# A change to a kernel

A Trainium2 kernel in Tile for eight cores. Each change is traced through the code before it is run; then its result is given, and at the end why.

## The inputs

From the reference program:

~~~python
D_MODEL = 1024
BATCH = 1
SEQ = 512
DEPTH = 1
N_ATTN_HEADS = 8
HEAD_DIM = 64
ATTN_WIDTH = N_ATTN_HEADS * HEAD_DIM
MOBA_BLOCK = 256
MOBA_TOPK = 3
MOBA_Q_BLOCK = 64
N_SGU_GROUPS = 8
SGU_GROUP_DIM = 64
SGU_WIDTH = N_SGU_GROUPS * SGU_GROUP_DIM
SGU_CHUNK = 128
D_FF = 2816
CONV_WIDTH = 3
N_MOD = 6
EPS = 1e-6
IN_WIDTH = 3 * ATTN_WIDTH + 2 * SGU_WIDTH + 2 * D_MODEL
kernel_name = 'hybrid_moba_gmlp_convffn_adaln'
_drawn_inputs = setup_float32
def setup_float32(seed: int = 0) -> dict:
    key = jax.random.key(0)
    ks = jax.random.split(key, 18)
    def nrm(k, shape, scale):
        return jax.random.normal(k, shape, jnp.float32) * scale
    L = DEPTH
    return {
        'x': nrm(ks[0], (BATCH, SEQ, D_MODEL), 1.0),
        'c': nrm(ks[1], (BATCH, D_MODEL), 1.0),
        'w_mod': nrm(ks[2], (L, D_MODEL, N_MOD * D_MODEL), 0.5 * D_MODEL ** -0.5),
        'b_mod': nrm(ks[3], (L, N_MOD * D_MODEL), 0.02),
        'g_mix': 1.0 + nrm(ks[4], (L, D_MODEL), 0.05),
        'w_in': nrm(ks[5], (L, D_MODEL, IN_WIDTH), D_MODEL ** -0.5),
        'g_sgu': 1.0 + nrm(ks[6], (L, SGU_WIDTH), 0.05),
        'w_sgu_s': nrm(ks[7], (L, N_SGU_GROUPS, SGU_CHUNK, SGU_CHUNK), SGU_CHUNK ** -0.5),
        'b_sgu_s': 1.0 + nrm(ks[8], (L, N_SGU_GROUPS, SGU_CHUNK), 0.1),
        'w_attn_br': nrm(ks[9], (L, ATTN_WIDTH, D_MODEL), ATTN_WIDTH ** -0.5),
        'w_sgu_br': nrm(ks[10], (L, SGU_WIDTH, D_MODEL), SGU_WIDTH ** -0.5),
        'w_out': nrm(ks[11], (L, D_MODEL, D_MODEL), D_MODEL ** -0.5),
        'g_ffn': 1.0 + nrm(ks[12], (L, D_MODEL), 0.05),
        'w_up': nrm(ks[13], (L, D_MODEL, 2 * D_FF), D_MODEL ** -0.5),
        'w_conv': nrm(ks[14], (L, CONV_WIDTH, 2 * D_FF), CONV_WIDTH ** -0.5),
        'b_conv': nrm(ks[15], (L, 2 * D_FF), 0.02),
        'w_down': nrm(ks[16], (L, D_FF, D_MODEL), D_FF ** -0.5),
        'g_final': 1.0 + nrm(ks[17], (D_MODEL,), 0.05),
    }
def setup_float32(seed=0):
    import zlib
    import numpy as np
    out = dict(_drawn_inputs(seed))
    spreads = {}
    factors = {'b_mod': 2.904,
     'g_mix': 6.102,
     'g_sgu': 8.0,
     'b_sgu_s': 5.113,
     'g_ffn': 4.069,
     'b_conv': 8.0}
    for name, (base, spread) in spreads.items():
        noise = np.random.default_rng([zlib.crc32(name.encode()), seed]).standard_normal(out[name].shape)
        drawn = base * np.exp(spread * noise) if base else spread * noise
        out[name] = jnp.asarray(drawn.astype(out[name].dtype))
    for name, factor in factors.items():
        out[name] = (out[name] * factor).astype(out[name].dtype)
    return out
def setup_inputs():
    return {k: jnp.asarray(v).astype(jnp.bfloat16) for k, v in setup_float32(0).items()}
~~~

## The kernel

This version passes the check below. Lines that stand in the diff are not repeated here, as marked.

~~~python
import concourse.bass as bass
from concourse.libnrt import PhysicalAddress, get_dma_mask_from_physical, logical_to_physical_core_id
from concourse import mybir
BF = mybir.dt.bfloat16
F32 = mybir.dt.float32
ACT = mybir.ActivationFunctionType
ALU = mybir.AluOpType
AX = mybir.AxisListType
SEQ8 = ("core_a", "core_b", "hbm")
EPS = 1e-6
NEG = -1e30
SYNC = mybir.DependencyInfo(mybir.DependencyClass.Sync, mybir.DependencyReason.DATA)
BLK = [(0, 128), (128, 128), (256, 96)]
def input_shard_spec():
    return {
        "x": (None, SEQ8, None),
# ... lines 17 to 22 stand in the diff
    }
def kernel(tc, ins, outs):
    nc = tc.nc
    V, S, G, T, P = nc.vector, nc.scalar, nc.gpsimd, nc.tensor, nc.sync
    x, c, w_mod, b_mod, g_mix = ins["x"], ins["c"], ins["w_mod"], ins["b_mod"], ins["g_mix"]
    w_in, g_sgu, w_sgu, b_sgu = ins["w_in"], ins["g_sgu"], ins["w_sgu_s"], ins["b_sgu_s"]
    w_ab, w_sb, w_out, g_ffn = ins["w_attn_br"], ins["w_sgu_br"], ins["w_out"], ins["g_ffn"]
    w_up, w_conv, b_conv, w_down, g_fin = ins["w_up"], ins["w_conv"], ins["b_conv"], ins["w_down"], ins["g_final"]
    out = outs[0]
# ... lines 32 to 42 stand in the diff
        tc.add_manual_dep(load.ins, inst.ins.name, SYNC, reason="keep the DMA queues free for the exchange")
        return load
    c_sb = sb([128, 1], BF, "c_sb")
    x_sb = sb([64, 1024], BF, "x_sb")
    wmod = sb([128, 6144], BF, "wmod")
    vec_sb = sb([48, 128], BF, "vec_sb")
    gmx_sb = sb([8, 128], BF, "gmx_sb")
    gff_sb = sb([8, 128], BF, "gff_sb")
    win = sb([128, 8, 576], BF, "win")
    P.dma_start(out=x_sb[:], in_=x[0, :, :])
    S.dma_start(out=c_sb[:], in_=c[0, :].rearrange("(p o) -> p o", o=1))
    S.preload_act_table(ACT.Abs_reciprocal_sqrt)
    P.dma_start(out=wmod[:, 0:2048], in_=w_mod[0, :, 0:2048])
    S.dma_start(out=vec_sb[:], in_=b_mod[0, :].rearrange("(j p) -> j p", p=128))
    pid = nc.sync.partition_id()
    def load_win(dst, col, n):
        return P.dma_start(out=win[:, :, dst:dst + n],
                           in_=w_in[0, :, bass.ds(pid * n + col, n)].rearrange("(c p) n -> p c n", p=128))
    load_win(0, 0, 64)
    load_win(64, 512, 64)
    P.dma_start(out=gmx_sb[:], in_=g_mix[0, :].rearrange("(j p) -> j p", p=128))
    idf = sb([128, 128], F32, "idf")
    idb = sb([128, 128], BF, "idb")
    ones = sb([128, 128], BF, "ones")
# ... lines 67 to 72 stand in the diff
    vaug = sb([128, 4, 65], BF, "vaug")
    m16 = sb([128, 16], F32, "m16")
    esel = sb([128, 2, 32], BF, "esel")
    pair = sb([128, 128], F32, "pair")
    G.memset(idf[:], 0.0)
    G.affine_select(out=idf[:], in_=idf[:], compare_op=ALU.not_equal, fill=1.0, base=0, pattern=[[-1, 128]], channel_multiplier=1)
    V.memset(zer[:], 0.0)
    V.memset(ones[:], 1.0)
    V.memset(mhalf[:], -0.5)
    V.memset(epsT[:], EPS)
    G.memset(mskN[:], 0.0)
# ... lines 84 to 89 stand in the diff
            T.matmul(pwm[:], lhsT=zer[:, 0:128], rhs=zer[:], start=True, stop=True, skip_group_check=True)
    modA_s = sb([128, 16], F32, "modA_s"); modA_d = sb([128, 8, 16], F32, "modA_d")
    modM_s = sb([128, 8], F32, "modM_s"); modM_d = sb([128, 8, 8], F32, "modM_d")
    modF_s = sb([128, 16], F32, "modF_s"); modF_d = sb([128, 8, 16], F32, "modF_d")
    modG_s = sb([1, 1024], BF, "modG_s"); modG_d = sb([8, 1024], BF, "modG_d")
# ... lines 95 to 102 stand in the diff
    y_d = [sb([128, 1024], BF, f"y_d{i}") for i in range(4)]
    o_s = [sb([128, 256], BF, f"o_s{i}") for i in range(2)]
    o_d = [sb([128, 8, 256], BF, f"o_d{i}") for i in range(2)]
# ... lines 106 to 113 stand in the diff
        inc = cc.remote_dma_broadcast_einops(d, s, remote_sem=sem, repeat=pat)
        cc.wait_inc(sem, inc, acquire=[d])
    def a2a(d, s, pat="R p (S s) -> S p R s"):
        sem = cc.sems[nsem[0]]; nsem[0] += 1
        inc = cc.remote_dma_broadcast_einops(d, s, remote_sem=sem, rearrange=pat)
        cc.wait_inc(sem, inc, acquire=[d])
    sqx = sb([64, 1024], BF, "sqx"); ssx = sb([64, 2], F32, "ssx"); rsx = sb([64, 1], F32, "rsx")
    tnh = sb([128, 1], F32, "tnh"); chalf = sb([128, 1], F32, "chalf"); cact = sb([128, 1], BF, "cact")
    warm(9)
    V.tensor_scalar(chalf[:], c_sb[:], 0.5, None, ALU.mult)
    V.scalar_tensor_tensor(sqx[:, 512:1024], x_sb[:, 512:1024], 1.0 / 1024, x_sb[:, 512:1024], ALU.mult, ALU.mult, accum_out=ssx[:, 1:2])
    S.activation(sqx[:, 0:512], x_sb[:, 0:512], ACT.Square, scale=1.0 / 32, accum_out=ssx[:, 0:1])
    ssq = sb([64, 1], F32, "ssq")
    V.tensor_tensor(ssq[:], ssx[:, 0:1], ssx[:, 1:2], ALU.add)
    V.tensor_copy(idb[:], idf[:])
    S.activation(rsx[:], ssq[:], ACT.Abs_reciprocal_sqrt, bias=epsT[0:64])
# ... lines 130 to 137 stand in the diff
        return pm
    vec = sb([128, 56], F32, "vec")
    b8 = sb([128, 48], F32, "b8")
    vt = ps(BF)
    T.transpose(vt[:, 0:48], vec_sb[:], idb[0:48, 0:48])
    pt = [ps(BF) for _ in range(2)]
    for h in range(2):
        V.tensor_scalar(xn[:, 512 * h:512 * h + 512], x_sb[:, 512 * h:512 * h + 512], rsx[:], None, ALU.mult)
        for k in range(4):
            kk = 4 * h + k
            T.transpose(pt[h][:, k * 64:k * 64 + 64], xn[:, kk * 128:kk * 128 + 128], idb[0:64, 0:64])
    warm(2)
    V.tensor_copy(xn_s[0][:], pt[0][:, 0:256])
    last_xn = V.tensor_copy(xn_s[1][:], pt[1][:, 0:256])
    V.scalar_tensor_tensor(cact[:], tnh[:], 1.0, chalf[:], ALU.add, ALU.mult)
    V.tensor_copy(vec[:, 0:48], vt[:, 0:48])
    V.tensor_scalar(b8[:], vec[:, 0:48], 0.125, None, ALU.mult)
    pmA = mod_mm(0, 16)
    last_modA = V.tensor_tensor(modA_s[:], pmA[:, 0:16], b8[:, 0:16], ALU.add)
    gather(xn_d[0][:], xn_s[0][:])
    gather(modA_d[:], modA_s[:])
# ... lines 159 to 174 stand in the diff
    P.dma_start(out=wsg[:], in_=w_sgu[0, 0, :, :])
    P.dma_start(out=bsg[:], in_=b_sgu[0, 0, :].rearrange("(p o) -> p o", o=1))
# ... lines 177 to 188 stand in the diff
    pg1 = ps(BF)
    T.transpose(pg1[:, 0:8], gmx_sb[:], idb[0:8, 0:8])
    V.tensor_copy(vec[:, 48:56], pg1[:, 0:8])
    xT = sb([128, 8, 64], F32, "xT")
    S.activation(xT[:].rearrange("p a b -> p (a b)"), pt2[:, 0:512], ACT.Copy)
    V.memset(qT[64:128, :], 0.0)
    V.memset(kT[64:128, :], 0.0)
    V.memset(vaug[:], 1.0)
    V.tensor_reduce(mA[:], modA_d[:].rearrange("p r f -> p f r"), AX.X, ALU.add)
    A1 = sb([128, 8], F32, "A1")
    V.scalar_tensor_tensor(A1[:], mA[:, 8:16], 1.0, vec[:, 48:56], ALU.add, ALU.mult)
    hT = sb([128, 8, 512], BF, "hT")
    for k in range(8):
        xnv = xn_d[k // 4][:].rearrange("p r (c s) -> p c r s", c=4)[:, k % 4]
        hk = hT[:, k].rearrange("p (r s) -> p r s", r=8)
        if k in (2, 5):
            S.activation(hk, xnv, ACT.Identity, scale=A1[:, k:k + 1], bias=mA[:, k:k + 1])
# ... lines 206 to 212 stand in the diff
    S.activation(qT[0:64, :], pq[0:64, :], ACT.Copy, scale=0.125)
    V.tensor_copy(kT[0:64, :], pk[64:128, :])
    def nat(p, t, w, c0, n, st):
        for k in range(8):
            T.matmul(p[:, w:w + n], lhsT=hT[:, k, t * 128:t * 128 + 128], rhs=win[:, k, c0:c0 + n],
                     start=(k == 0 and st), stop=(k == 7), skip_group_check=True)
    gvu = sb([128, 4, 128], F32, "gvu")
# ... lines 220 to 313 stand in the diff
    V.tensor_reduce(pair[:, 0:32], idf[:].rearrange("p (r i) -> p i r", i=32), AX.X, ALU.add)
    for u in range(2):
        V.tensor_copy(esel[:, u, 16 * u:16 * u + 16], m16[:])
    for u in range(1, 4):
# ... lines 318 to 378 stand in the diff
    for h, hs in enumerate(halves):
# ... lines 380 to 398 stand in the diff
    for h in range(2):
        T.matmul(pgb[h][:], lhsT=ones[0:8, :], rhs=modG_d[:, 512 * h:512 * h + 512], start=True, stop=True)
    warm(5)
    rs2 = sb([128, 64], F32, "rs2")
    S.activation(rs2[:], pss[:, 0:64], ACT.Abs_reciprocal_sqrt, scale=1.0 / 1024, bias=epsT[:])
    S.preload_act_table(ACT.Silu)
    h2t = sb([128, 8, 64], F32, "h2t")
    for qd in range(4):
        hs = slice(2 * qd, 2 * qd + 2)
        if qd % 2 == 0:
            V.tensor_tensor(x2A[:, halves[qd // 2]], x2[:, halves[qd // 2]], bc4(A2, halves[qd // 2]), ALU.mult)
        V.tensor_tensor(h2t[:, hs], x2A[:, hs], rs2[:].unsqueeze(1).broadcast_to([128, 2, 64]), ALU.mult)
        last_h2 = V.tensor_tensor(h2_s[qd][:].rearrange("p (c s) -> p c s", c=2), h2t[:, hs],
                                  bc4(mF, hs), ALU.add)
        gather(h2_d[qd][:], h2_s[qd][:])
    gate(P.dma_start(out=wdn[:, 0:2], in_=w_down[0, 0:256, :].rearrange("(b p) n -> p b n", p=128)), last_h2)
# ... lines 415 to 422 stand in the diff
        n = BLK[b][1]
        V.tensor_tensor(wdg[0:n, b], wdn[0:n, b], gbc[0:n], ALU.mult)
    hv = [h2_d[h][:].rearrange("p r (c s) -> p c r s", c=2) for h in range(4)]
    ff = [sb([128, 512], BF, f"ff{b}") for b in range(3)]
    ta = [[sb([128, 512], F32, f"t{b}{g}") for g in range(2)] for b in range(2)]
    sl = [sb([128, 512], F32, f"sl{b}") for b in range(2)]
    def up(pu, b, g, ks):
        o, n = BLK[b]
        for k in ks:
            T.matmul(pu[0:n], lhsT=wup[:, k, 352 * g + o:352 * g + o + n], rhs=hv[k // 2][:, k % 2], start=(k == 0), stop=(k == 7))
    def conv(pu, b, g):
        o, n = BLK[b]
        tt = ta[b % 2][g]
        w = lambda i: cvT[0:n, b, 4 * g + i:4 * g + i + 1]
        S.activation(tt[0:n], pu[0:n], ACT.Identity, scale=w(2), bias=w(3))
        V.scalar_tensor_tensor(tt[0:n, 1:], pu[0:n, 0:511], w(1), tt[0:n, 1:], ALU.mult, ALU.add)
        V.scalar_tensor_tensor(tt[0:n, 2:], pu[0:n, 0:510], w(0), tt[0:n, 2:], ALU.mult, ALU.add)
    def glu(b):
        n = BLK[b][1]
        S.activation(sl[b % 2][0:n], ta[b % 2][0][0:n], ACT.Silu)
        rows = lambda a: a.rearrange("p (r t i) -> p r t i", t=4, i=16)
        (V if b == 2 else G).tensor_tensor(ff[b][0:n].rearrange("p (t r i) -> p r t i", t=4, i=16), rows(sl[b % 2][0:n]), rows(ta[b % 2][1][0:n]), ALU.mult)
    for b in range(3):
        pus = [ps() for _ in range(2)]
        if b == 0:
            for qd in range(4):
                for g in range(2):
                    up(pus[g], b, g, (2 * qd, 2 * qd + 1))
        for g in range(2):
            if b:
                up(pus[g], b, g, range(8))
            conv(pus[g], b, g)
            if g == 1 - b // 2:
                fold_gate(b)
        glu(b)
    S.preload_act_table(ACT.Abs_reciprocal_sqrt)
    def down(py, t, h, bs):
        for b in bs:
            n = BLK[b][1]
            T.matmul(py[:], lhsT=ff[b][0:n, 128 * t:128 * t + 128],
                     rhs=wdg[0:n, b, 512 * h:512 * h + 512], start=(b == 0), stop=(b == 2))
    order = [(t, h) for t in range(4) for h in range(2)]
    pys = {}
    for t, h in order[0:6]:
        pys[t, h] = ps()
        down(pys[t, h], t, h, (0, 1))
    pF = []
    def residual(a):
        pF.append(ps())
        for cb in range(8):
            hp = 32 * (cb // 2)
            T.matmul(pF[a][hp:hp + 32, (cb % 2) * 128:(cb % 2) * 128 + 128], lhsT=x2[:, cb, 32 * a:32 * a + 32], rhs=idf[:],
                     start=(cb % 2 == 0), stop=False, skip_group_check=True)
    residual(0)
    for t, h in order:
        if (t, h) not in pys:
            pys[t, h] = ps()
            down(pys[t, h], t, h, (0, 1))
        down(pys[t, h], t, h, (2,))
        dst = y_s[t][:, 512 * h:512 * h + 512]
        if h:
            V.tensor_copy(dst, pys[t, h][:])
        else:
            S.activation(dst, pys[t, h][:], ACT.Copy)
        if h:
            a2a(y_d[t][:], y_s[t][:], "R (S i) f -> S (R i) f")
    rs3 = [sb([128, 1], F32, f"rs3{a}") for a in range(2)]
    ss3 = [sb([128, 1], F32, f"ss3{a}") for a in range(2)]
    sq3 = sb([128, 256], BF, "sq3")
    residual(1)
    for a in range(2):
        for u in range(2):
            for q in range(4):
                T.matmul(pF[a][32 * q:32 * q + 32, 0:256], lhsT=esel[:, u], rhs=y_d[2 * a + u][:, 256 * q:256 * q + 256],
                         start=False, stop=(u == 1), skip_group_check=True)
        S.activation(sq3[:], pF[a][:, 0:256], ACT.Square, accum_out=ss3[a][:])
        pz = ps()
        T.matmul(pz[:, 0:1], lhsT=pair[:], rhs=ss3[a][:], start=True, stop=True)
        S.activation(rs3[a][:], pz[:, 0:1], ACT.Abs_reciprocal_sqrt, scale=1.0 / 1024, bias=epsT[:])
        V.scalar_tensor_tensor(o_s[a][:], pF[a][:, 0:256], rs3[a][:], gfb[:], ALU.mult, ALU.mult)
    def route(arm, a, b):
        base = arm.logical - arm.logical % 8
        src, dst = (logical_to_physical_core_id(base + q, arm.node_id_4) for q in (a, b))
        mask = get_dma_mask_from_physical(src, dst)
        return PhysicalAddress.from_phys(dst, node_id=arm.node_id_4), mask, bin(mask).count("1")
    osem = cc.sems[nsem[0]:nsem[0] + 2]
    for arm in tc.SwitchCoreId([E.Pool], n=128):
        r = arm.logical % 8
        to, mask, _ = route(arm, r, 0)
        for j in range(2):
            cc.remote_dma(o_d[j][:, r], o_s[j][:], remote_sem=osem[j], pid=to.pnc, routing_id=to.rid, dma_engine_mask=mask)
        if r == 0:
            total = sum(route(arm, q, 0)[2] for q in range(8))
            for j in range(2):
                cc.wait_inc(osem[j], total, acquire=[o_d[j][:]])
    ov = out[0].rearrange("(r a s) (q n) -> a q s r n", r=8, a=2, q=4)
    for a in range(2):
        for q in range(4):
            (P if q % 2 else S).dma_start(out=ov[a, q], in_=o_d[a][32 * q:32 * q + 32])
    es.close()
~~~

## The check

Each version is built for the chip and then run in the instruction-level simulator with its race detector on. The run must end, and the outputs must be finite and agree with the reference within bounds. A version can fail by a data race, a semaphore race, a deadlock, NaN or inf, wrong values, a read of memory that it has not written, or a refusal by the build. The simulator fills memory that was never written with NaN and refuses most reads of bytes that still belong to an earlier tile. Tile gives a tile its slot at its first write; tiles of one tag take their slots in the order in which the code first writes them, while other ready work may be reordered; a deadlock over slots is found when the kernel is built.

## Change 1, to the kernel above

~~~diff
--- before.py
+++ after.py
@@ -17,6 +17,9 @@
         "c": (None, SEQ8),
         "w_mod": (None, SEQ8, None),
         "w_down": (None, SEQ8, None),
+        "w_attn_br": (None, None, SEQ8),
+        "w_sgu_br": (None, None, SEQ8),
+        "w_out": (None, SEQ8, None),
         "g_sgu": (None, SEQ8),
         "w_sgu_s": (None, SEQ8, None, None),
         "b_sgu_s": (None, SEQ8, None),
@@ -32,11 +35,15 @@
     from contextlib import ExitStack
     es = ExitStack()
     cp = es.enter_context(tc.sbuf_pool(name="cp", bufs=1))
-    psp = es.enter_context(tc.psum_pool(name="psp", bufs=8))
+    psp = es.enter_context(tc.psum_pool(name="psp", bufs=1))
     def sb(shape, dt, name):
         return cp.tile(shape, dt, name=name)
-    def ps(dt=F32, name="mm"):
-        return psp.tile([128, 512 if dt == F32 else 1024], dt, name=name, tag="mm")
+    bank = [0]
+    order8 = (5, 6, 2, 4, 3, 0, 1, 7)
+    def ps(dt=F32, b=None):
+        if b is None:
+            b = order8[bank[0] % 8]; bank[0] += 1
+        return psp.tile([128, 512 if dt == F32 else 1024], dt, name=f"ps{b}", tag=f"b{b}")
     E = mybir.EngineType
     es.enter_context(tc.manual_schedule(engines={E.PE, E.Activation, E.DVE, E.SP, E.Pool}))
     def gate(load, inst):
@@ -67,6 +74,7 @@
     zer = sb([128, 512], BF, "zer")
     mskN = sb([128, 128], BF, "mskN")
     mskT = sb([128, 128], BF, "mskT")
+    tri = sb([128, 128], BF, "tri")
     mhalf = sb([128, 4], F32, "mhalf")
     epsT = sb([128, 1], F32, "epsT")
     qT = sb([128, 512], BF, "qT"); kT = sb([128, 512], BF, "kT")
@@ -84,6 +92,8 @@
     G.affine_select(out=mskN[:], in_=mskN[:], compare_op=ALU.is_ge, fill=NEG, base=0, pattern=[[-1, 128]], channel_multiplier=1)
     G.memset(mskT[:], 0.0)
     G.affine_select(out=mskT[:], in_=mskT[:], compare_op=ALU.is_ge, fill=NEG, base=0, pattern=[[1, 128]], channel_multiplier=-1)
+    G.memset(tri[:], 1.0)
+    G.affine_select(out=tri[:], in_=tri[:], compare_op=ALU.is_ge, fill=0.0, base=0, pattern=[[1, 128]], channel_multiplier=-1)
     def warm(n):
         pwm = ps()
         for _ in range(n):
@@ -95,8 +105,11 @@
     xn_s = [sb([128, 256], BF, f"xn_s{i}") for i in range(2)]
     xn_d = [sb([128, 8, 256], BF, f"xn_d{i}") for i in range(2)]
     ss_s = sb([128, 4], F32, "ss_s"); ss_d = sb([128, 8, 4], F32, "ss_d")
-    gt_s = sb([128, 2, 512], BF, "gt_s"); gt_d = sb([128, 8, 2, 64], BF, "gt_d")
-    at_s = sb([128, 512], BF, "at_s"); at_d = sb([128, 8, 64], BF, "at_d")
+    gt_s = sb([128, 2, 512], BF, "gt_s")
+    at_s = [sb([128, 256], BF, f"at_s{i}") for i in range(2)]
+    at_d = [sb([128, 8, 256], BF, f"at_d{i}") for i in range(2)]
+    z_s = [sb([128, 1024], BF, f"z_s{i}") for i in range(4)]
+    z_d = [sb([128, 1024], BF, f"z_d{i}") for i in range(4)]
     h2_s = [sb([128, 128], BF, f"h2_s{i}") for i in range(4)]
     h2_d = [sb([128, 8, 128], BF, f"h2_d{i}") for i in range(4)]
     y_s = [sb([128, 1024], BF, f"y_s{i}") for i in range(4)]
@@ -106,8 +119,8 @@
     for t in o_d:
         V.memset(t[:], 0.0)
     cc = es.enter_context(tc.collective(
-        replica_groups=[list(range(8))], sems=19,
-        shared_outs=[t[:] for t in (modA_d, modM_d, modF_d, modG_d, *xn_d, ss_d, gt_d, at_d, *h2_d, *y_d, *o_d)]))
+        replica_groups=[list(range(8))], sems=23,
+        shared_outs=[t[:] for t in (modA_d, modM_d, modF_d, modG_d, *xn_d, ss_d, *at_d, *z_d, *h2_d, *y_d, *o_d)]))
     nsem = [0]
     def gather(d, s, pat="R p f -> S p R f"):
         sem = cc.sems[nsem[0]]; nsem[0] += 1
@@ -130,8 +143,8 @@
     S.preload_act_table(ACT.Gelu_apprx_tanh)
     S.activation(tnh[:], c_sb[:], ACT.Tanh, scale=0.5)
     xn = sb([64, 1024], BF, "xn")
-    def mod_mm(j0, n):
-        pm = ps()
+    def mod_mm(j0, n, pm=None):
+        pm = pm or ps()
         for j in range(n):
             T.matmul(pm[:, j:j + 1], lhsT=wmod[:, (j0 + j) * 128:(j0 + j + 1) * 128], rhs=cact[:],
                      start=(j == 0), stop=True, skip_group_check=True)
@@ -159,16 +172,14 @@
     gather(xn_d[1][:], xn_s[1][:])
     mA = sb([128, 16], F32, "mA")
     mM = sb([128, 8], F32, "mM"); mF = sb([128, 16], F32, "mF")
-    wbr = sb([128, 8, 1024], BF, "wbr")
-    wo = sb([128, 8, 1024], BF, "wo")
-    def load_wbr(i, q):
-        p0, w = ((0, w_ab), (64, w_sb))[i]
-        return P.dma_start(out=wbr[p0:p0 + 64, :, 512 * q:512 * q + 512],
-                           in_=w[0, :, 512 * q:512 * q + 512].rearrange("(r p) n -> p r n", p=64))
+    wbr = sb([128, 8, 128], BF, "wbr")
+    wo = sb([128, 1024], BF, "wo")
+    cv = sb([8, 352], BF, "cv")
     gate(load_win(128, 2048, 64), last_modA)
     load_win(192, 1536, 64)
     load_win(256, 1024, 64)
-    load_win(320, 2560, 256)
+    load_win(320, 2560, 128)
+    load_win(448, 3584, 128)
     wsg = sb([128, 128], BF, "wsg")
     bsg = sb([128, 1], BF, "bsg")
     gsg = sb([128, 64], BF, "gsg")
@@ -177,12 +188,15 @@
     P.dma_start(out=gsg[:], in_=g_sgu[0:1, :].broadcast_to([128, 64]))
     P.dma_start(out=gff_sb[:], in_=g_ffn[0, :].rearrange("(j p) -> j p", p=128))
     load_mod = lambda j0, n: P.dma_start(out=wmod[:, 128 * j0:128 * (j0 + n)], in_=w_mod[0, :, 128 * j0:128 * (j0 + n)])
+    for h in range(2):
+        P.dma_start(out=cv[4 * h:4 * h + 3, :], in_=w_conv[0, :, bass.ds(pid * 352 + 2816 * h, 352)])
+        P.dma_start(out=cv[4 * h + 3:4 * h + 4, :], in_=b_conv[0:1, bass.ds(pid * 352 + 2816 * h, 352)])
+    for i, w in enumerate((w_ab, w_sb)):
+        P.dma_start(out=wbr[64 * i:64 * i + 64], in_=w[0, :, :].rearrange("(r p) n -> p r n", p=64))
+    P.dma_start(out=wo[:], in_=w_out[0, :, :])
     load_mod(16, 8)
-    load_wbr(0, 0)
-    load_mod(40, 8)
     bgf = sb([1, 1024], BF, "bgf")
     eighth = sb([1, 1], BF, "eighth")
-    P.dma_start(out=bgf[:], in_=b_mod[0:1, 5120:6144])
     pt2 = ps(BF)
     for k in range(8):
         T.transpose(pt2[:, k * 64:k * 64 + 64], x_sb[:, k * 128:k * 128 + 128], idb[0:64, 0:64])
@@ -206,7 +220,7 @@
         else:
             V.tensor_scalar(hk, xnv, A1[:, k:k + 1], mA[:, k:k + 1], ALU.mult, ALU.add)
     warm(7)
-    pq = ps(); pk = ps()
+    pq = ps(b=0); pk = ps(b=1)
     for i, k in enumerate((0, 1, 2, 3, 4, 6, 5, 7)):
         T.matmul(pq[0:64, :], lhsT=win[:, k, 0:64], rhs=hT[:, k], start=(i == 0), stop=(i == 7))
         T.matmul(pk[64:128, :], lhsT=win[:, k, 64:128], rhs=hT[:, k], start=(i == 0), stop=(i == 7))
@@ -220,94 +234,121 @@
     sqv = sb([128, 4, 64], F32, "sqv")
     negm = sb([128, 4], F32, "negm")
     dg = sb([128, 512], BF, "dg")
-    pv = [ps() for _ in range(2)]
-    for t in range(2):
-        nat(pv[0], t, t * 128, 128, 128, t == 0)
-    pS = {}
-    for i in (3, 2, 1, 0):
-        pS[i] = ps()
-        n = (i + 1) * 128
-        T.matmul(pS[i][:, 0:n], lhsT=qT[:, i * 128:n], rhs=kT[:, 0:n], start=True, stop=False, skip_group_check=True)
-        T.matmul(pS[i][:, i * 128:n], lhsT=idb[:], rhs=mskN[:], start=False, stop=True, skip_group_check=True)
-    for t in range(2, 4):
-        nat(pv[1], t, (t - 2) * 128, 128, 128, t == 2)
-    for i in (3, 2, 1, 0):
-        V.tensor_reduce(negm[:, i:i + 1], pS[i][:, 0:(i + 1) * 128], AX.X, ALU.max, negate=True)
-    S.activation(gvu[:, 0:2], pv[0][:, 0:256].rearrange("p (t n) -> p t n", t=2), ACT.Gelu_apprx_tanh)
-    for i in (3, 2):
-        S.activation(dg[:, i * 128:i * 128 + 128], idb[:], ACT.Copy, scale=negm[:, i:i + 1])
-    S.activation(gvu[:, 2:4], pv[1][:, 0:256].rearrange("p (t n) -> p t n", t=2), ACT.Gelu_apprx_tanh)
-    S.preload_act_table(ACT.Exp)
-    for i in (1, 0):
-        V.tensor_scalar(dg[:, i * 128:i * 128 + 128], idb[:], negm[:, i:i + 1], None, ALU.mult)
-    for t in range(4):
-        last_ss = V.scalar_tensor_tensor(sqv[:, t], gvu[:, t, 0:64], 1.0, gvu[:, t, 0:64], ALU.mult, ALU.mult, accum_out=ss_s[:, t:t + 1])
-    gather(ss_d[:], ss_s[:])
     wsgT = sb([128, 128], BF, "wsgT")
     gff = sb([128, 8], F32, "gff")
-    pw = ps(BF)
+    cvT = sb([128, 3, 8], F32, "cvT")
+    PT = [sb([128, 384], BF, "PT0"), sb([128, 4, 256], BF, "PT1")]
+    ssr = sb([128, 4], F32, "ssr"); rsv = sb([128, 4], F32, "rsv")
+    vsn = sb([128, 4, 64], BF, "vsn")
+    comb = sb([128, 4, 128], BF, "comb")
+    rec = sb([128, 4, 1], F32, "rec")
+    def score(i, b):
+        p = ps(b=b)
+        n = (i + 1) * 128
+        T.matmul(p[:, 0:n], lhsT=qT[:, i * 128:n], rhs=kT[:, 0:n], start=True, stop=False, skip_group_check=True)
+        T.matmul(p[:, i * 128:n], lhsT=idb[:], rhs=mskN[:], start=False, stop=True, skip_group_check=True)
+        return p
+    def row_max(i, p):
+        V.tensor_reduce(negm[:, i:i + 1], p[:, 0:(i + 1) * 128], AX.X, ALU.max, negate=True)
+    def diag(i):
+        V.tensor_scalar(dg[:, i * 128:i * 128 + 128], idb[:], negm[:, i:i + 1], None, ALU.mult)
+    def square(t):
+        return V.scalar_tensor_tensor(sqv[:, t], gvu[:, t, 0:64], 1.0, gvu[:, t, 0:64], ALU.mult, ALU.mult, accum_out=ss_s[:, t:t + 1])
+    def score_T(p, o, kt, c0, first):
+        c0 = max(c0, kt * 128)
+        n = (256 if c0 < 256 else 512) - c0
+        T.matmul(p[:, o:o + n], lhsT=kT[:, kt * 128:kt * 128 + 128], rhs=qT[:, c0:c0 + n], start=first, stop=False, skip_group_check=True)
+        T.matmul(p[:, o:o + n], lhsT=ones[:], rhs=dg[:, c0:c0 + n], start=False, stop=kt * 128 < c0, skip_group_check=True)
+        if c0 == kt * 128:
+            T.matmul(p[:, o:o + 128], lhsT=idb[:], rhs=mskT[:], start=False, stop=True, skip_group_check=True)
+    pv = [ps(b=2), ps(b=5)]
+    pS = {}
+    for u in range(2):
+        for t in range(2):
+            nat(pv[u], 2 * u + t, t * 128, 128, 128, t == 0)
+        for i, b in (((1, 3), (0, 4)), ((3, 6), (2, 7)))[u]:
+            pS[i] = score(i, b)
+    for u in range(2):
+        S.activation(gvu[:, 2 * u:2 * u + 2], pv[u][:, 0:256].rearrange("p (t n) -> p t n", t=2), ACT.Gelu_apprx_tanh)
+    S.preload_act_table(ACT.Exp)
+    row_max(1, pS[1]); row_max(0, pS[0])
+    diag(1); diag(0)
+    for t in range(4):
+        last_ss = square(t)
+    gather(ss_d[:], ss_s[:])
+    row_max(3, pS[3]); row_max(2, pS[2])
+    diag(3); diag(2)
+    pT0 = ps(b=3)
+    score_T(pT0, 0, 0, 0, True)
+    score_T(pT0, 256, 1, 0, False)
+    S.activation(PT[0][:], pT0[:, 0:384], ACT.Exp)
+    pvv = ps(b=0)
+    for t in range(4):
+        nat(pvv, t, t * 64, 256, 64, t == 0)
+    V.tensor_copy(vaug[:, :, 0:64], pvv[:, 0:256].rearrange("p (t n) -> p t n", t=4))
+    pw = ps(BF, b=1)
     T.transpose(pw[:, 0:128], wsg[:], idb[:])
     T.transpose(pw[:, 128:136], gff_sb[:], idb[0:8, 0:8])
-    V.tensor_copy(wsgT[:], pw[:, 0:128])
+    for b, (o, n) in enumerate(BLK):
+        T.transpose(pw[0:n, 136 + b * 8:144 + b * 8], cv[:, o:o + n], idb[0:8, 0:8])
+    V.tensor_tensor(wsgT[:], pw[:, 0:128], tri[:], ALU.mult)
     V.tensor_copy(gff[:], pw[:, 128:136])
-    pg = [ps() for _ in range(2)]
+    V.tensor_copy(cvT[:, 0:2].rearrange("p b f -> p (b f)"), pw[:, 136:152])
+    V.tensor_copy(cvT[0:96, 2], pw[0:96, 152:160])
+    pg = [ps(b=2), ps(b=4)]
     def gate_mm(g, ks):
         for k in ks:
             T.matmul(pg[g][:], lhsT=win[:, k, 320 + 128 * g:448 + 128 * g], rhs=hT[:, k], start=(k == 0), stop=(k == 7))
-    pmM = mod_mm(16, 8)
-    V.tensor_tensor(modM_s[:], pmM[:, 0:8], b8[:, 16:24], ALU.add)
-    gather(modM_d[:], modM_s[:])
-    G.affine_select(out=wsgT[:], in_=wsgT[:], compare_op=ALU.is_ge, fill=0.0, base=0, pattern=[[1, 128]], channel_multiplier=-1)
     gate_mm(0, range(0, 2))
-    PT = sb([128, 4, 512], BF, "PT")
-    for kt in (3, 2, 1, 0):
-        o = kt * 128
-        pT = ps()
-        T.matmul(pT[:, o:512], lhsT=kT[:, o:o + 128], rhs=qT[:, o:512], start=True, stop=False, skip_group_check=True)
-        T.matmul(pT[:, o:512], lhsT=ones[:], rhs=dg[:, o:512], start=False, stop=False, skip_group_check=True)
-        T.matmul(pT[:, o:o + 128], lhsT=idb[:], rhs=mskT[:], start=False, stop=True, skip_group_check=True)
-        S.activation(PT[:, kt, o:512], pT[:, o:512], ACT.Exp)
-    pvv = ps()
-    for t in range(4):
-        nat(pvv, t, t * 64, 256, 64, t == 0)
-    ssr = sb([128, 4], F32, "ssr"); rsv = sb([128, 4], F32, "rsv")
+    pT1 = [ps(b=5), ps(b=6)]
+    for kt in range(4):
+        score_T(pT1[kt // 2], 256 * (kt % 2), kt, 256, kt % 2 == 0)
+    S.activation(PT[1][:, 0:2].rearrange("p a b -> p (a b)"), pT1[0][:], ACT.Exp)
+    S.activation(PT[1][:, 2:4].rearrange("p a b -> p (a b)")[:, 0:384], pT1[1][:, 0:384], ACT.Exp)
     V.tensor_reduce(ssr[:], ss_d[:].rearrange("p r f -> p f r"), AX.X, ALU.add)
     V.tensor_scalar(ssr[:], ssr[:], 1.0 / 512, EPS, ALU.mult, ALU.add)
     G.tensor_tensor(rsv[:], ssr[:], mhalf[:], ALU.pow)
-    vsn = sb([128, 4, 64], BF, "vsn")
-    for t in range(4):
-        V.scalar_tensor_tensor(vsn[:, t], gvu[:, t, 0:64], rsv[:, t:t + 1], gsg[:], ALU.mult, ALU.mult)
-    S.activation(vaug[:, :, 0:64], pvv[:, 0:256].rearrange("p (t n) -> p t n", t=4), ACT.Copy)
-    gate_mm(0, range(2, 3))
-    gate(load_wbr(1, 0), last_ss)
-    load_wbr(0, 1)
-    load_wbr(1, 1)
-    comb = sb([128, 4, 128], BF, "comb")
-    po = ps()
-    for i in range(4):
-        for kt in range(i + 1):
-            T.matmul(po[:, i * 65:i * 65 + 65], lhsT=PT[:, kt, i * 128:i * 128 + 128], rhs=vaug[:, kt],
-                     start=(i == 0 and kt == 0), stop=(kt == i), skip_group_check=True)
-    pov = po[:, 0:260].rearrange("p (t n) -> p t n", t=4)
-    rec = sb([128, 4, 1], F32, "rec")
-    V.reciprocal(rec[:], pov[:, :, 64:65])
-    V.tensor_tensor(comb[:, :, 0:64], pov[:, :, 0:64], rec[:].broadcast_to([128, 4, 64]), ALU.mult)
-    gate_mm(0, range(3, 4))
-    pmx = ps()
-    T.matmul(pmx[:, 0:256], lhsT=wsgT[:], rhs=vsn[:].rearrange("p t n -> p (t n)"), start=True, stop=True)
-    gate_mm(0, range(4, 6))
-    last_cmb = V.scalar_tensor_tensor(comb[:, :, 64:128], pmx[:, 0:256].rearrange("p (t n) -> p t n", t=4), bsg[:], gvu[:, :, 64:128], ALU.add, ALU.mult)
-    psg = ps(BF)
-    for t in range(4):
-        last_tr = T.transpose(psg[:, t * 128:t * 128 + 128], comb[:, t], idb[:])
-    last_at = V.tensor_scalar(at_s[:], psg[:, 0:512], 0.5, None, ALU.mult)
-    a2a(at_d[:], at_s[:])
-    gate_mm(0, range(6, 8))
-    S.activation(gt_s[:, 0], pg[0][:], ACT.Tanh, scale=0.5)
-    gate_mm(1, range(8))
-    last_gt = S.activation(gt_s[:, 1], pg[1][:], ACT.Tanh, scale=0.5)
+    def keysT(i, kt):
+        if i < 2:
+            o = 256 * kt + 128 * (i - kt)
+            return PT[0][:, o:o + 128]
+        o = 128 * (i - max(kt, 2))
+        return PT[1][:, kt, o:o + 128]
+    gates = {0: [[(0, 2, 4)], [(0, 4, 6)]], 1: [[(0, 6, 8)], [(1, 0, 3)]]}
+    for u in range(2):
+        ts = slice(2 * u, 2 * u + 2)
+        for g, a, b in gates[u][0]:
+            gate_mm(g, range(a, b))
+        if u:
+            S.activation(gt_s[:, 0], pg[0][:], ACT.Tanh, scale=0.5)
+        po = ps(b=(7, 1)[u])
+        for j in range(2):
+            i = 2 * u + j
+            for kt in range(i + 1):
+                T.matmul(po[:, j * 65:j * 65 + 65], lhsT=keysT(i, kt), rhs=vaug[:, kt],
+                         start=(j == 0 and kt == 0), stop=(kt == i), skip_group_check=True)
+        pov = po[:, 0:130].rearrange("p (t n) -> p t n", t=2)
+        V.reciprocal(rec[:, ts], pov[:, :, 64:65])
+        V.tensor_tensor(comb[:, ts, 0:64], pov[:, :, 0:64], rec[:, ts].broadcast_to([128, 2, 64]), ALU.mult)
+        for t in range(2 * u, 2 * u + 2):
+            V.scalar_tensor_tensor(vsn[:, t], gvu[:, t, 0:64], rsv[:, t:t + 1], gsg[:], ALU.mult, ALU.mult)
+        for g, a, b in gates[u][1]:
+            gate_mm(g, range(a, b))
+        pmx = ps(b=(3, 5)[u])
+        T.matmul(pmx[:, 0:128], lhsT=wsgT[:], rhs=vsn[:, ts].rearrange("p t n -> p (t n)"), start=True, stop=True)
+        V.scalar_tensor_tensor(comb[:, ts, 64:128], pmx[:, 0:128].rearrange("p (t n) -> p t n", t=2), bsg[:], gvu[:, ts, 64:128], ALU.add, ALU.mult)
+        psg = ps(BF, b=(0, 6)[u])
+        for j in range(2):
+            T.transpose(psg[:, j * 128:j * 128 + 128], comb[:, 2 * u + j], idb[:])
+        last_at = V.tensor_scalar(at_s[u][:], psg[:, 0:256], 0.5, None, ALU.mult)
+        gather(at_d[u][:], at_s[u][:])
+    gate_mm(1, range(3, 8))
+    S.activation(gt_s[:, 1], pg[1][:], ACT.Tanh, scale=0.5)
     S.preload_act_table(ACT.Abs_reciprocal_sqrt)
-    a2a(gt_d[:], gt_s[:], "R p g (S s) -> S p R g s")
+    pmM = ps(b=7)
+    pmM = mod_mm(16, 8, pmM)
+    V.tensor_tensor(modM_s[:], pmM[:, 0:8], b8[:, 16:24], ALU.add)
+    gather(modM_d[:], modM_s[:])
     V.memset(esel[:], 0.0)
     V.memset(eighth[:], 0.125)
     V.tensor_reduce(m16[:], idb[:].rearrange("p (r i) -> p i r", i=16), AX.X, ALU.add)
@@ -318,61 +359,62 @@
         V.tensor_copy(pair[:, 32 * u:32 * u + 32], pair[:, 0:32])
     wup = sb([128, 8, 704], BF, "wup")
     wdn = sb([128, 3, 1024], BF, "wdn")
-    cv = sb([8, 352], BF, "cv")
     gfb = sb([128, 256], BF, "gfb")
-    def load_wo(q):
-        return P.dma_start(out=wo[:, 2 * q:2 * q + 2], in_=w_out[0, 256 * q:256 * q + 256, :].rearrange("(r p) n -> p r n", p=128))
     def load_wup(kh, h):
         return P.dma_start(out=wup[:, 4 * kh:4 * kh + 4, 352 * h:352 * h + 352],
                            in_=w_up[0, 512 * kh:512 * kh + 512, bass.ds(pid * 352 + 2816 * h, 352)].rearrange("(c p) n -> p c n", p=128))
-    gate(load_wo(0), last_tr)
-    load_wo(1)
-    gate(load_wo(2), last_gt)
-    load_wo(3)
-    load_mod(24, 16)
+    gate(load_mod(24, 16), last_at)
+    load_mod(40, 8)
+    P.dma_start(out=bgf[:], in_=b_mod[0:1, 5120:6144])
     load_wup(0, 0)
-    load_wup(0, 1)
-    for h in range(2):
-        P.dma_start(out=cv[4 * h:4 * h + 3, :], in_=w_conv[0, :, bass.ds(pid * 352 + 2816 * h, 352)])
-        P.dma_start(out=cv[4 * h + 3:4 * h + 4, :], in_=b_conv[0:1, bass.ds(pid * 352 + 2816 * h, 352)])
-    mT = sb([128, 8, 64], BF, "mT")
-    m1 = sb([128, 8, 64], BF, "m1")
-    m2 = sb([128, 8, 64], BF, "m2")
-    pa = [ps() for _ in range(2)]
-    pb = [ps() for _ in range(2)]
-    ga = gt_d[:, 0:4].rearrange("p r g s -> p (r g) s")
-    gs = gt_d[:, 4:8].rearrange("p r g s -> p (r g) s")
-    for h in range(2):
-        for cb in range(4):
-            col = (4 * h + cb) * 128
-            for r in range(8):
-                st = (cb == 0 and r == 0)
-                T.matmul(pa[h][:, cb * 64:cb * 64 + 64], lhsT=wbr[0:64, r, col:col + 128], rhs=at_d[0:64, r], start=st, stop=(r == 7), skip_group_check=True)
-                T.matmul(pb[h][:, cb * 64:cb * 64 + 64], lhsT=wbr[64:128, r, col:col + 128], rhs=at_d[64:128, r], start=st, stop=(r == 7), skip_group_check=True)
-        hs = slice(4 * h, 4 * h + 4)
-        V.scalar_tensor_tensor(m1[:, hs], ga[:, hs], 1.0, pa[h][:, 0:256].rearrange("p (c s) -> p c s", c=4), ALU.add, ALU.mult)
-        V.scalar_tensor_tensor(m2[:, hs], gs[:, hs], 1.0, pb[h][:, 0:256].rearrange("p (c s) -> p c s", c=4), ALU.add, ALU.mult)
-        V.tensor_tensor(mT[:, hs], m1[:, hs], m2[:, hs], ALU.add)
+    mT = sb([128, 512], BF, "mT")
+    m1 = [sb([128, 256], BF, f"m1{u}") for u in range(2)]
+    m2 = [sb([128, 256], BF, f"m2{u}") for u in range(2)]
+    for u in range(2):
+        pa = ps(b=(3, 1)[u]); pb = ps(b=(0, 7)[u])
+        for r in range(8):
+            T.matmul(pa[:, 0:256], lhsT=wbr[0:64, r], rhs=at_d[u][0:64, r], start=(r == 0), stop=(r == 7))
+            T.matmul(pb[:, 0:256], lhsT=wbr[64:128, r], rhs=at_d[u][64:128, r], start=(r == 0), stop=(r == 7))
+        cs = slice(256 * u, 256 * u + 256)
+        V.scalar_tensor_tensor(m1[u][:], gt_s[:, 0, cs], 1.0, pa[:, 0:256], ALU.add, ALU.mult)
+        V.scalar_tensor_tensor(m2[u][:], gt_s[:, 1, cs], 1.0, pb[:, 0:256], ALU.add, ALU.mult)
+        rows = lambda a: a[:].rearrange("p (r t i) -> p r t i", t=4, i=16)
+        V.tensor_tensor(mT[:].rearrange("p (t r i) -> p r t i", t=4, i=16)[:, 4 * u:4 * u + 4], rows(m1[u]), rows(m2[u]), ALU.add)
     V.tensor_reduce(mM[:], modM_d[:].rearrange("p r f -> p f r"), AX.X, ALU.add)
+    for t in range(4):
+        for h in range(2):
+            pz = ps()
+            T.matmul(pz[:], lhsT=mT[:, 128 * t:128 * t + 128], rhs=wo[:, 512 * h:512 * h + 512], start=True, stop=True)
+            dst = z_s[t][:, 512 * h:512 * h + 512]
+            if h:
+                last_z = V.tensor_copy(dst, pz[:])
+            else:
+                S.activation(dst, pz[:], ACT.Copy)
+        a2a(z_d[t][:], z_s[t][:], "R (S i) f -> S (R i) f")
+    gate(load_wup(0, 1), last_z)
+    load_wup(1, 0)
+    load_wup(1, 1)
+    pmF = mod_mm(24, 16)
+    V.tensor_tensor(modF_s[:], pmF[:, 0:16], b8[:, 24:40], ALU.add)
+    gather(modF_d[:], modF_s[:])
     pgr = [ps() for _ in range(2)]
     for h in range(2):
         T.matmul(pgr[h][0:1, :], lhsT=cact[:], rhs=wmod[:, 5120 + 512 * h:5632 + 512 * h], start=True, stop=False)
         T.matmul(pgr[h][0:1, :], lhsT=eighth[:], rhs=bgf[:, 512 * h:512 * h + 512], start=False, stop=True)
         S.activation(modG_s[:, 512 * h:512 * h + 512], pgr[h][0:1, :], ACT.Copy)
     gather(modG_d[:], modG_s[:], "R p f -> S (R p) f")
+    A2 = sb([128, 8], F32, "A2")
+    V.tensor_reduce(mF[:], modF_d[:].rearrange("p r f -> p f r"), AX.X, ALU.add)
+    V.scalar_tensor_tensor(A2[:], mF[:, 8:16], 1.0, gff[:], ALU.add, ALU.mult)
+    pw2 = [ps() for _ in range(2)]
+    for t in range(4):
+        for cb in range(8):
+            T.matmul(pw2[cb // 4][:, (cb % 4) * 64 + 16 * t:(cb % 4) * 64 + 16 * t + 16], lhsT=z_d[t][:, cb * 128:cb * 128 + 128],
+                     rhs=esel[:, 0, 0:16], start=(t == 0 and cb % 4 == 0), stop=(t == 3), skip_group_check=True)
     x2 = sb([128, 8, 64], F32, "x2")
     xg = sb([128, 8, 64], F32, "xg")
     sq2 = sb([128, 8, 64], BF, "sq2")
     x2A = sb([128, 8, 64], F32, "x2A")
-    pw2 = [ps() for _ in range(2)]
-    for kh in range(2):
-        for h in range(2):
-            for cb in range(4):
-                col = (4 * h + cb) * 128
-                for k in range(4 * kh, 4 * kh + 4):
-                    T.matmul(pw2[h][:, cb * 64:cb * 64 + 64], lhsT=wo[:, k, col:col + 128], rhs=mT[:, k],
-                             start=(cb == 0 and k == 0), stop=(k == 7), skip_group_check=True)
-    pmF = mod_mm(24, 16)
     pss = ps()
     halves = [slice(0, 4), slice(4, 8)]
     bc4 = lambda v, hs: v[:, hs].unsqueeze(2).broadcast_to([128, hs.stop - hs.start, 64])
@@ -380,19 +422,8 @@
         V.tensor_tensor(xg[:, hs], pw2[h][:, 0:256].rearrange("p (c s) -> p c s", c=4), bc4(mM, hs), ALU.mult)
         V.tensor_tensor(x2[:, hs], xg[:, hs], xT[:, hs], ALU.add)
         S.activation(sq2[:, hs], x2[:, hs], ACT.Square)
-    last_F = V.tensor_tensor(modF_s[:], pmF[:, 0:16], b8[:, 24:40], ALU.add)
-    gather(modF_d[:], modF_s[:])
-    gate(load_wup(1, 0), last_F)
-    load_wup(1, 1)
     for b in range(8):
         T.matmul(pss[:, 0:64], lhsT=ones[:], rhs=sq2[:, b], start=(b == 0), stop=(b == 7))
-    A2 = sb([128, 8], F32, "A2")
-    V.tensor_reduce(mF[:], modF_d[:].rearrange("p r f -> p f r"), AX.X, ALU.add)
-    V.scalar_tensor_tensor(A2[:], mF[:, 8:16], 1.0, gff[:], ALU.add, ALU.mult)
-    cvT = sb([128, 3, 8], F32, "cvT")
-    pc = ps(BF)
-    for b, (o, n) in enumerate(BLK):
-        T.transpose(pc[0:n, b * 8:b * 8 + 8], cv[:, o:o + n], idb[0:8, 0:8])
     gbc = sb([128, 1024], BF, "gbc")
     wdg = sb([128, 3, 1024], BF, "wdg")
     pgb = [ps() for _ in range(2)]
@@ -415,8 +446,6 @@
     P.dma_start(out=wdn[0:96, 2], in_=w_down[0, 256:352, :])
     for q in range(4):
         P.dma_start(out=gfb[32 * q:32 * q + 32, :], in_=g_fin[256 * q:256 * q + 256].rearrange("(o n) -> o n", o=1).broadcast_to([32, 256]))
-    S.activation(cvT[:, 0:2].rearrange("p b f -> p (b f)"), pc[:, 0:16], ACT.Copy)
-    S.activation(cvT[0:96, 2], pc[0:96, 16:24], ACT.Copy)
     for h in range(2):
         S.activation(gbc[:, 512 * h:512 * h + 512], pgb[h][:], ACT.Copy)
     def fold_gate(b):
~~~

### Trace

1. The diff, hunk by hunk.
 - Shard specs for `w_attn_br`, `w_sgu_br` (columns) and `w_out` (rows).
 - PSUM pool: eight tags `b0`..`b7`, `bufs=1`, with rotation `order8` or an explicit `b`.
 - New `tri` mask. `gt_d` goes; `at_s`/`at_d` split in two; four `z_s`/`z_d`; 23 semaphores.
 - `mod_mm` takes a tile; `wbr`/`wo` shrink; `cv` loads move up; gate columns split.
 - Attention is rewritten with `score_T`, `PT[0]`, `PT[1]`, fixed banks and two token halves.
 - Projections become column-parallel, then row-parallel with `a2a` of partials; `pw2` sums them through `esel`.
 - `modF`, `modG`, `A2` and `cvT` move.

2. Does the semaphore array fit? Uses: `xn` 2, `modA` 1, `ss` 1, `at` 2, `modM` 1, `z` 4, `modF` 1, `modG` 1, `h2` 4, `y` 4, `osem` 2. The sum is 23, and each takes its own `nsem` entry. The list of `shared_outs` names `*at_d` and `*z_d`. Closed.

3. Early rotation. `warm(9)` takes b5, `vt` b6, `pt` b2 and b4, `warm(2)` b3, `pmA` b0, `pt2` b1, `pg1` b7, `warm(7)` b5. Then `pq = ps(b=0); pk = ps(b=1)`: b0's last reader is `last_modA` and b1's is the `xT` activation, both earlier in code. Eight tags of 2 KiB fill the 16 KiB per partition exactly.

4. Can the fixed banks deadlock? Successions:
 - b2: `pt[0]`, `pv[0]`, `pg[0]`.
 - b5: warm, `pv[1]`, `pT1[0]`, `pmx` u=1.
 - b3: warm, `pS[1]`, `pT0`, `pmx` u=0, `pa` u=0.
 - b4: `pt[1]`, `pS[0]`, `pg[1]`.
 - b6: `vt`, `pS[3]`, `pT1[1]`, `psg` u=1.
 - b7: `pg1`, `pS[2]`, `po` u=0, `pmM`, `pb` u=1.
 - b0: `pq`, `pvv`, `psg` u=0, `pb` u=0.
 - b1: `pk`, `pw`, `po` u=1, `pa` u=1.

 Each predecessor's last reader precedes the successor's first write in code. For example `row_max(1, pS[1])` needs only score 1, then `pT0` writes b3. The Vector stream runs row maxima 1 and 0, diagonals, four squares (needing the two Gelus, which need `pv`), then maxima 3 and 2. PE issues all of `pv` and `pS` before `pT0`, so no wait points forward.

5. Later rotation. The counter stands at 9, so the eight `pz` tiles take b6, b2, b4, b3, b0, b1, b7, b5. The previous tenants (`psg`, `pg`, `pa`, `pb`, `pmx`) are all read before. Then `pmF` b6, `pgr` b2/b4, `pw2` b3/b0, `pss` b1, `pgb` b7/b5, warm b6, and `pus` follows the `pgr`, `pw2`, `pss`/`pgb[0]` banks. `pF[0]` is allocated after six `pys`; the ninth tile of that run lands on `pys[0,0]`, whose Copy comes earlier. Closed.

6. Transposed scores, first tile. `score_T(pT0, 0, 0, 0, True)` writes 0:256 with `start`, adds `dg`, masks 0:128. `score_T(pT0, 256, 1, 0, False)` has c0=128, n=128 and writes 256:384. Does its `start=False` add to old data? The Trainium skill's PSUM page says a first matmul clears the bits over the whole 2 KiB bank, so the first write there overwrites. Exp reads exactly 0:384. `keysT` gives offsets 0, 128 and 256 for (0,0), (1,0), (1,1): right.

7. Second tile. kt=0: c0=256, n=256, `stop` true, no mask. kt=1: columns 256:512. kt=2: start, mask on 0:128. kt=3: c0=384, n=128 at 256:384. Exp reads 512 columns and then 384. `keysT(3,3)` gives `PT[1][:, 3, 0:128]`, and (3,2) gives offset 128. Nothing unwritten is read; `PT[1][:, 3, 128:256]` stays unread.

8. Is `dg` complete? `pT0` reads 0:256 after `diag(1); diag(0)`; `pT1` reads 256:512 after `diag(3); diag(2)`. Yes.

9. `pw` and `tri`. `tri` uses the old causal selection (pattern 1, multiplier -1), so the multiply gives the same triangle. The `cv` transposes write 136:144, 144:152 and 96 rows of 152:160; the copies read those spans. Starts are even, counts 8, so the two-byte pairing fits. Vector has one PSUM input.

10. Gate slices: (0,0..2), (0,2..4), (0,4..6), (0,6..8), then (1,0..3), (1,3..8). Each k occurs once. Weight columns `pid*128+2560` and `pid*128+3584` are this core's 128 features of each gate, matching the column-sharded `wbr`, so local `gt_s` needs no exchange.

11. Projection. `at_d[u]` holds [128, head, 256 tokens]; `pa` contracts 64 rows per head over r=0..7, and `pb` uses rows 64:128 in another bank (b3/b0, then b1/b7). Row tiles thus never share a bank. `m1` tokens are (r t i) with r=4; the writes go to `mT` columns 128t+16r+i, with r in 4u..4u+3. Both halves cover all 512 columns.

12. Output partials. `pz` = 128 tokens of group t by 512 features over this core's 128 rows of `w_out`. `"R (S i) f -> S (R i) f"` sends 16 tokens to each core. `esel[:, 0, 0:16]` is `m16`, 1 where p%16 equals i, so `pw2` sums the eight cores. Its column (cb%4)*64+16t is local token 16t+i. At t=0, cb=0 and cb=4 clear the two banks, and the rest overwrite or add as needed. `esel` is filled by Vector long before. bf16 rounding of partials is what `y_s` already carries.

13. Loads. `load_mod(16, 8)` precedes `pmM`; `load_mod(24, 16)`, `load_mod(40, 8)` and `bgf` wait only on `last_at`, and their readers come later. `load_wup(0, 1)` waits on `last_z`, which depends on no later SP load. `wo` and `wbr` are loaded ungated. No dropped name (`last_tr`, `last_gt`, `last_F`) is still used.

14. SBUF: `wbr` and `wo` fall from 32 KiB to 4 KiB per partition; the new `z` and `at` buffers add about 25 KiB, `gt_d` and part of `PT` go. No growth. Exchanges appear in the same order on every core, each send before its own wait.

15. Weighing: no fault was found. The riskiest new access is the PSUM reuse by fixed banks, closed by readers that precede every successor; next is `start=False` into fresh columns, closed by the bank-wide clear. The forecast is a pass, with remaining risk in rounding and builder checks not shown.

Verdict before the run: it passes the check (chance of passing: 85 in 100).

### Result

The version passed the check.

## Why change 1 passed

A near version deadlocked:

~~~text
concourse.bass_interp.DeadlockException: Deadlock detected!
Tile ps1_534 (needed by I-535, InstMatmult from kernel.py::323) is waiting for a slot of tag 'b1' of pool 'psp' (bufs=1); all of that tag's slots are held by ps1_482.
If the tiles on a line above must be live at the same time, raise bufs= for their tag or give some of them another tag.
Core 0, ins I-536, InstMatmult from kernel.py::323 deadlocked waiting for instruction I-535, InstMatmult from kernel.py::323 to start in instruction I-536
Core 0, ins I-537, InstMatmult from kernel.py::323 deadlocked waiting for instruction I-536, InstMatmult from kernel.py::323 to start in instruction I-537
[cut]
~~~

From that version to this one:

~~~diff
--- before.py
+++ after.py
@@ -293,4 +293,7 @@
         T.transpose(pw[0:n, 136 + b * 8:144 + b * 8], cv[:, o:o + n], idb[0:8, 0:8])
     V.tensor_tensor(wsgT[:], pw[:, 0:128], tri[:], ALU.mult)
+    V.tensor_copy(gff[:], pw[:, 128:136])
+    V.tensor_copy(cvT[:, 0:2].rearrange("p b f -> p (b f)"), pw[:, 136:152])
+    V.tensor_copy(cvT[0:96, 2], pw[0:96, 152:160])
     pg = [ps(b=2), ps(b=4)]
     def gate_mm(g, ks):
@@ -317,4 +320,6 @@
         for g, a, b in gates[u][0]:
             gate_mm(g, range(a, b))
+        if u:
+            S.activation(gt_s[:, 0], pg[0][:], ACT.Tanh, scale=0.5)
         po = ps(b=(7, 1)[u])
         for j in range(2):
@@ -338,6 +343,4 @@
         last_at = V.tensor_scalar(at_s[u][:], psg[:, 0:256], 0.5, None, ALU.mult)
         gather(at_d[u][:], at_s[u][:])
-        if u == 0:
-            S.activation(gt_s[:, 0], pg[0][:], ACT.Tanh, scale=0.5)
     gate_mm(1, range(3, 8))
     S.activation(gt_s[:, 1], pg[1][:], ACT.Tanh, scale=0.5)
@@ -355,7 +358,4 @@
     for u in range(1, 4):
         V.tensor_copy(pair[:, 32 * u:32 * u + 32], pair[:, 0:32])
-    V.tensor_copy(gff[:], pw[:, 128:136])
-    V.tensor_copy(cvT[:, 0:2].rearrange("p b f -> p (b f)"), pw[:, 136:152])
-    V.tensor_copy(cvT[0:96, 2], pw[0:96, 152:160])
     wup = sb([128, 8, 704], BF, "wup")
     wdn = sb([128, 3, 1024], BF, "wdn")
@@ -425,5 +425,4 @@
     for b in range(8):
         T.matmul(pss[:, 0:64], lhsT=ones[:], rhs=sq2[:, b], start=(b == 0), stop=(b == 7))
-    A2 = sb([128, 8], F32, "A2")
     gbc = sb([128, 1024], BF, "gbc")
     wdg = sb([128, 3, 1024], BF, "wdg")
~~~

The weakest place is tag `b1`, which has one slot (`bufs=1`). It passes from `pw` to the second half's `po` (`po = ps(b=(7, 1)[u])`).

`pw` holds the transposes of `wsg`, `gff_sb` and `cv`. All its readers now stand together: the multiply by `tri` into `wsgT`, the copy into `gff`, and both copies into `cvT`. They depend only on the transposes and on `tri`, which is filled near the start, and they stand on Vector before any reader of that `po`. So `pw` can be released before the first `po` matmul of `u=1`.

In the near version the `gff` and `cvT` copies stood after the `pair` loop, behind that `po`. Vector was then to run `V.reciprocal(rec[:, ts], pov[:, :, 64:65])`, which reads `po`, before them, while `po` needed the slot they still held. The message fits: `ps1_534`, needed by matmul I-535, waits for `b1`, held by `ps1_482`. Counted from the hunk headers, line 323 of the near version is the matmul into `po`, and only the `po` of `u=1` has tag `b1`; the tenant of `b1` before it is `pw`. The diff also moves the first Tanh behind the last matmuls into `pg[0]` and drops a second `A2` line; neither touches `b1`.

The message adds that all slots of the tag were held. By the check's text, a deadlock over slots is found when the kernel is built.

On a chip. No chip run of this version is shown, and a pass in the simulator leaves that open.

The trace in hindsight. Step 4 decided it: it lists `b1` as `pk, pw, po u=1, pa u=1` and states that each last reader precedes the successor's first write, which is the condition the near version broke. Step 9 names the copies that empty `pw`, though without tying them to `b1`. The recounts hold: 23 semaphores, `pz` banks from b6 round to b5, `keysT` offsets 0, 128 and 256, and 32 KiB falling to 4 KiB. The pass settles, for the simulator, the doubts about builder checks, rounding of the bf16 partials and `start=False` into fresh columns.

To carry over. When PSUM tiles get fixed one-slot tags, list the tenants of each tag and check that every reader of the old tenant, including late copies of a shared transpose tile, comes on its engine before any instruction that depends on the next tenant.
